# A change to a kernel

A Trainium2 kernel in raw Bass. Each change is traced through the code before it is run; then its result is given, and at the end why.

## The inputs

From the reference program:

~~~python
D_MODEL = 1024
BATCH = 1
SEQ = 1024
DEPTH = 2
DEC_BATCH = 8
DEC_SEQ = 4
PAST_LEN = 4096
PAGE_SIZE = 128
D_HEAD = 64
H_SB = 8
H_DSA = 8
KV_DSA = 2
H_IDX = 8
D_IDX = 64
DSA_TOPK = 256
Q_BLOCK = 128
ROPE_THETA = 10000.0
RK_N = 64
RK_H = D_MODEL // RK_N
RK_DECAY_LORA = 64
RK_AAA_LORA = 64
RK_GATE_LORA = 160
RK_GN_EPS = 64e-5
D_FF = 2816
CONV_W = 3
NORM_EPS = 1e-6
N_ATT_LAYERS = (DEPTH + 1) // 2
N_RWKV_LAYERS = DEPTH // 2
ATT_WIDTH = (H_SB + H_DSA) * D_HEAD
SPLIT_SIZES = (H_SB * D_HEAD, H_SB * D_HEAD, H_SB * D_HEAD,
               H_DSA * D_HEAD, KV_DSA * D_HEAD, KV_DSA * D_HEAD,
               H_IDX * D_IDX, D_IDX, H_IDX)
SPLIT_POINTS = [int(s) for s in np.cumsum(SPLIT_SIZES)[:-1]]
ATT_IN = int(sum(SPLIT_SIZES))
kernel_name = 'sb_dsa_rwkv7_convffn_step'
~~~

The reference program's inputs, by name, type and shape:

~~~text
x_prompt: float32 [1, 1024, 1024]
x_sample: float32 [8, 4, 1024]
cache_sb_k: float32 [1, 320, 128, 8, 64]
cache_sb_v: float32 [1, 320, 128, 8, 64]
cache_dsa_k: float32 [1, 320, 128, 2, 64]
cache_dsa_v: float32 [1, 320, 128, 2, 64]
cache_idx_k: float32 [1, 320, 128, 64]
page_table: int32 [8, 32]
state_wkv: float32 [1, 8, 16, 64, 64]
state_shift: float32 [1, 8, 1024]
state_ffn_conv: float32 [2, 8, 2, 5632]
norm_mix_pre: float32 [2, 1024]
norm_mix_post: float32 [2, 1024]
norm_ffn_pre: float32 [2, 1024]
norm_ffn_post: float32 [2, 1024]
att_w_in: float32 [1, 1024, 2888]
att_w_out: float32 [1, 1024, 1024]
rk_mix: float32 [1, 6, 1024]
rk_w_r: float32 [1, 1024, 1024]
rk_w_k: float32 [1, 1024, 1024]
rk_w_v: float32 [1, 1024, 1024]
rk_w_o: float32 [1, 1024, 1024]
rk_w0: float32 [1, 1024]
rk_w1: float32 [1, 1024, 64]
rk_w2: float32 [1, 64, 1024]
rk_a0: float32 [1, 1024]
rk_a1: float32 [1, 1024, 64]
rk_a2: float32 [1, 64, 1024]
rk_g1: float32 [1, 1024, 160]
rk_g2: float32 [1, 160, 1024]
rk_k_k: float32 [1, 1024]
rk_k_a: float32 [1, 1024]
rk_r_k: float32 [1, 16, 64]
rk_ln_w: float32 [1, 1024]
rk_ln_b: float32 [1, 1024]
ffn_w_up: float32 [2, 1024, 5632]
ffn_conv_w: float32 [2, 3, 5632]
ffn_conv_b: float32 [2, 5632]
ffn_w_down: float32 [2, 2816, 1024]
~~~

## The kernel

This version passes the check below. Parts that the changes do not touch are left out, as marked.

~~~python
from contextlib import ExitStack
import concourse.bass as bass
from concourse import mybir
F32 = mybir.dt.float32
BF16 = mybir.dt.bfloat16
I32 = mybir.dt.int32
ACT = mybir.ActivationFunctionType
ALU = mybir.AluOpType
AX = mybir.AxisListType
P = 128
D = 1024
KD = D // P
SEQ = 1024
NT = SEQ // P
NB, NQ = 8, 4
NS = NB * NQ
# ... lines 17 to 33 left out
        self.eng, self.sem, self.base, self.n, self.start = eng, sem, 0, 0, 0
# ... lines 35 to 54 left out
    def sem(self, name):
        s = self.nc.alloc_semaphore(f"{self.name}_{name}")
        self.sems.append(s)
        return s
# ... lines 59 to 75 left out
    at = t * P // GP * GW + t * P % GP
    return slice(at, at + P)
def batch_cols(b):
    at = b // 2 * GW + GP + b % 2 * NQ
# ... lines 80 to 87 left out
        block = s.block()
# ... lines 89 to 119 left out
        (gained, tabled, followed, squared, rooted, inverted, normed, turned, even_turned, copied, even_copied) = (s.sem(x) for x in (
            "gained", "tabled", "followed", "squared", "rooted", "inverted", "normed", "turned", "even_turned", "copied", "even_copied"))
        block = s.block()
# ... lines 123 to 129 left out
        def _(sp):
            for t in range(NT):
                sp.dma_start(xin(t), x_prompt[0, t * P:(t + 1) * P, :]).then_inc(loaded[t], 16)
            sp.dma_start(xin(NT)[0:NS, :], x_sample.rearrange("b t d -> (b t) d")).then_inc(loaded[NT], 16)
            with nc.allow_non_contiguous_dma(reason="4 KiB of gains, one per partition"):
                sp.dma_start(gcol[:, :], gain.rearrange("(k p) -> p k", p=P)).then_inc(gained, 16)
            for dst_w, dram in follow:
                sp.dma_start(dst_w, dram).then_inc(followed, 16)
            with nc.allow_non_contiguous_dma(reason="1 KiB of page numbers, in the order of the loads"):
                for b in range(NB):
                    half, b4 = b // 4, b % 4
                    dst = K.pages_units[0:1, half * 4 * NPG:(half + 1) * 4 * NPG].rearrange("o (c b u) -> o c b u", b=4, u=4)[:, :, b4, :]
                    sp.dma_start(dst, page_table[b:b + 1, :].rearrange("o (c u) -> o c u", u=4)).then_inc(tabled, 16)
            sp.wait_ge(copied, NT + 1)
            sp.dma_start(K.x_save, xT[:, :, :]).then_inc(K.saved, 16)
            sp.wait_ge(tabled, 16 * NB)
            sp.wait_ge(followed, 16 * len(follow))
# ... lines 147 to 167 left out
        def _(act):
            for t in range(NT + 1):
                n = rows(t)
                act.wait_ge(loaded[t], 16)
                if t >= 2:
                    act.wait_ge(even_turned, t - 1)
                act.activation(xn(t)[0:n, :], xin(t)[0:n, :], ACT.Square, accum_out=scale[0:n, t:t + 1]).then_inc(squared, 1)
                act.wait_ge(squared, t + 1)
                act.activation(scale[0:n, t:t + 1], scale[0:n, t:t + 1], ACT.Sqrt, bias=K.eps[0:n, 0:1], scale=1.0 / D).then_inc(rooted, 1)
                act.wait_ge(turned, t + 1)
                if t < NT:
                    act.activation(xT[:, :, tile_cols(t)], raw[t % 2][:, :, 0:n], ACT.Copy).then_inc(copied, 1)
                else:
                    for k in range(KD):
                        last = act.activation(spread_groups(xT[:, k, :]), raw[t % 2][:, k, 0:n].rearrange("p (g n) -> p g n", g=GROUPS), ACT.Copy)
                    last.then_inc(copied, 1)
        @block.vector
        def _(dve):
            def take(t):
                n = rows(t)
                dve.wait_ge(even_turned, t + 1)
                dve.tensor_tensor(hT[:, :, t * P:t * P + n], even[t % 2][:, :, 0:n], gcol[:, :].unsqueeze(2).to_broadcast([P, KD, n]),
                                  ALU.mult).then_inc(even_copied, 1)
            for t in range(NT + 1):
                n = rows(t)
                dve.wait_ge(rooted, t + 1)
                dve.reciprocal(scale[0:n, t:t + 1], scale[0:n, t:t + 1]).then_inc(inverted, 1)
                if t == 1:
                    dve.wait_ge(gained, 16)
                if t >= 1:
                    take(t - 1)
                dve.wait_ge(inverted, t + 1)
                dve.tensor_scalar(xn(t)[0:n, :], xin(t)[0:n, :], scale[0:n, t:t + 1], None, ALU.mult).then_inc(normed, 1)
            take(NT)
def input_rounds(W, A):
    DHS = bass.ds
    def pair_src(i, base):
        return [(W[:, :, DHS(i * P + base, P)], slice(0, P))]
    def qb_src(i):
        return [(W[:, :, DHS(i * DH + OFF_QB, DH)], slice(0, DH)),
                (W[:, :, DHS(i * DH + OFF_QB + HP * DH, DH)], slice(DH, P))]
    ki = [(W[:, :, OFF_KI:OFF_KI + DH], slice(0, DH)), (W[:, :, OFF_KI:OFF_KI + DH], slice(DH, P))]
    wi = [(W[:, :, OFF_WI:OFF_WI + 8], slice(0, 8))]
    index = [
        (2, lambda i: pair_src(2 * i, OFF_QI), "rope", lambda i: A.qi[:, DHS(2 * i, 1), :],
         lambda i: pair_src(2 * i + 1, OFF_QI), "rope", lambda i: A.qi[:, DHS(2 * i + 1, 1), :]),
        (1, lambda i: ki, "rope", lambda i: A.ki[:, :, :],
         lambda i: wi, "weights", lambda i: A.wi[:, :]),
    ]
    others = [
        (4, lambda i: pair_src(i, 0), "query", lambda i: A.qa[:, DHS(i, 1), :],
         lambda i: pair_src(i, OFF_KA), "copy", lambda i: A.ka[:, DHS(i, 1), :]),
        (4, lambda i: pair_src(i, OFF_VA), "copy", lambda i: A.va[:, DHS(i, 1), :],
         qb_src, "rope", lambda i: A.qb[:, DHS(i, 1), :]),
        (1, lambda i: pair_src(0, OFF_VB), "copy", lambda i: A.vb[:, :, :],
         lambda i: pair_src(0, OFF_KB), "rope", lambda i: A.kb[:, :, :]),
    ]
    return index, others
def stage_project(nc, K, name, rounds, hT, A, w, done_too=None, junk=None):
    with Stage(nc, name) as s:
        cos, sin, half = K.tables
        acc = [s.ps(f"acc{u}", [P, NCH, 512]) for u in range(2)]
        w_loaded = [s.sem(f"w_loaded{u}") for u in range(2)]
        product, taken, steps = s.sem("product"), s.sem("taken"), s.sem("steps")
        search = Threshold(s, junk) if junk is not None else None
        if done_too is not None:
            s.sems.append(done_too)
        block = s.block()
        n_loads = [[len(r[1 + 3 * u](0)) for u in range(2)] for r in rounds]
        @block.sync
        def _(sp):
            sp.sem_inc(w_loaded[0], 16)
            sp.sem_inc(w_loaded[1], 16)
            done = 0
            for n, r in enumerate(rounds):
                for i in range(1 if n == 0 else 0, r[0]):
                    for u in range(2):
                        sp.wait_ge(product, 2 * (done + i) + u - 1)
                        for src, cols in r[1 + 3 * u](i):
                            sp.dma_start(w[u][:, :, cols], src).then_inc(w_loaded[u], 16)
                done += r[0]
            if done_too is not None:
                sp.wait_ge(done_too, 16)
        @block.tensor
        def _(pe):
            done, loads = 0, [0, 0]
            for n, r in enumerate(rounds):
                for i in range(r[0]):
                    for u in range(2):
                        loads[u] += n_loads[n][u]
                        pe.wait_ge(w_loaded[u], 16 * loads[u])
                        if done + i >= 1:
                            pe.wait_ge(taken, 2 * (done + i) + u - 1)
                        m = 8 if r[2 + 3 * u] == "weights" else P
                        for c in range(NCH):
                            for k in range(KD):
                                last = pe.matmul(acc[u][0:m, c, 0:CW], w[u][:, k, 0:m], hT[:, k, c * CW:(c + 1) * CW],
                                                 start=(k == 0), stop=(k == KD - 1))
                        last.then_inc(product, 1)
                done += r[0]
        @block.vector
        def _(dve):
            link = Link(dve, steps)
            kinds = [r[2 + 3 * u] for r in rounds for i in range(r[0]) for u in range(2)]
            room = [2 if kind == "rope" else 4 for kind in kinds]
            asked = done = 0
            for n, r in enumerate(rounds):
                for i in range(r[0]):
# ... lines 276 to 281 stand in the diff
                        if kind == "query":
                            dve.tensor_scalar(dst, chunks(acc[u]), DH ** -0.5, None, ALU.mult).then_inc(taken, 1)
                        elif kind == "copy":
                            dve.tensor_copy(dst, chunks(acc[u])).then_inc(taken, 1)
                        elif kind == "weights":
                            dve.tensor_copy(row3(dst), acc[u][0:8, :, 0:CW]).then_inc(taken, 1)
                        else:
                            dve.tensor_tensor(dst, chunks(acc[u]), row3(cos[:, :]), ALU.mult)
                            for q in range(4):
                                a, b = 32 * q, 32 * (q ^ 1)
                                last = dve.tensor_tensor(row3(half[a:a + 32, :]), acc[u][b:b + 32, :, 0:CW],
                                                         row3(sin[b:b + 32, :]), ALU.mult)
# ... lines 294 to 304 stand in the diff
                search.finish(dve, A.least[:, :])
def stage_rows(nc, K, A, O):
# ... lines 307 to 313 stand in the diff
            for t in range(NT + 1):
# ... lines 315 to 321 stand in the diff
                    pe.transpose(tp[t % 2][0:n, 1, f * P:(f + 1) * P], A.va[:, f, cols], K.ident[:, :])
                pe.transpose(tp[t % 2][0:n, 2, 0:P], A.kb[:, 0, cols], K.ident[:, :])
                pe.transpose(tp[t % 2][0:n, 2, P:2 * P], A.vb[:, 0, cols], K.ident[:, :])
                pe.transpose(tp[t % 2][0:n, 2, 2 * P:2 * P + DH], A.ki[0:DH, 0, cols], K.ident[0:DH, 0:DH]).then_inc(turned, 1)
        @block.vector
        def _(dve):
            for t in range(NT + 1):
                n = P if t < NT else NS
# ... lines 330 to 346 stand in the diff
                    dst = [o[0, 0][rows] for o in (O.sb_k_p, O.sb_v_p, O.dsa_k_p, O.dsa_v_p, O.idx_k_p)]
                    dst = [d.rearrange("t h d -> t (h d)") for d in dst[:4]] + dst[4:]
                else:
                    n = NS
                    dst = [o[0].rearrange("b t h d -> (b t) (h d)") for o in (O.sb_k_s, O.sb_v_s, O.dsa_k_s, O.dsa_v_s)]
                    dst.append(O.idx_k_s[0].rearrange("b t d -> (b t) d"))
                for d, src in zip(dst, (r[0:n, 0, :], r[0:n, 1, :], r[0:n, 2, 0:P], r[0:n, 2, P:2 * P], r[0:n, 2, 256:320])):
                    sp.dma_start(d, src).then_inc(stored[t % 2], 16)
            sp.wait_ge(stored[0], 80 * 5)
            sp.wait_ge(stored[1], 80 * 4)
CHOOSING = [qt for qt in range(NT) if (qt + 1) * P > TOPK]
def index_scores(A, qt):
    at = sum((t + 1) * P for t in CHOOSING if t < qt)
    return A.scores[:, at:at + (qt + 1) * P]
def stage_index_prompt(nc, K, A, free, follow):
    units = [(qt, h) for qt in CHOOSING for h in range(8)]
    with Stage(nc, "index") as s:
        kept = [free[:, i * SEQ:(i + 1) * SEQ] for i in range(3)]
        prod = [s.ps(f"prod{i}", [P, 1024]) for i in range(3)]
        product, relued, weighed, turned, laid, followed = (s.sem(x) for x in ("product", "relued", "weighed", "turned", "laid", "followed"))
        block = s.block()
        @block.sync
        def _(sp):
            for dst_w, dram in follow:
                sp.dma_start(dst_w, dram).then_inc(followed, 16)
            sp.wait_ge(followed, 16 * len(follow))
        @block.tensor
        def _(pe):
            for t in range(NT + 1):
                n = P if t < NT else NS
                last = pe.transpose(prod[2][0:n, t * 8:t * 8 + 8], A.wi[:, t * P:t * P + n], K.ident[0:8, 0:8])
            last.then_inc(turned, 1)
            for u, (qt, h) in enumerate(units):
                if u >= 3:
                    pe.wait_ge(relued, u - 2)
                if u == 2:
                    pe.wait_ge(laid, 2)
                rows = slice((h % 2) * DH, (h % 2) * DH + DH)
                w = (qt + 1) * P
                for a in range(0, w, 512):
                    b = min(a + 512, w)
                    last = pe.matmul(prod[u % 3][:, a:b], A.qi[rows, h // 2, qt * P:(qt + 1) * P], A.ki[rows, 0, a:b],
                                     start=True, stop=True)
                last.then_inc(product, 1)
        @block.scalar
        def _(act):
            for u, (qt, h) in enumerate(units):
                w = (qt + 1) * P
                act.wait_ge(product, u + 1)
                if u >= 3:
                    act.wait_ge(weighed, u - 2)
                act.activation(kept[u % 3][:, 0:w], prod[u % 3][:, 0:w], ACT.Relu).then_inc(relued, 1)
        @block.vector
        def _(dve):
            dve.wait_ge(turned, 1)
            for n, ts in ((P, slice(0, NT)), (NS, slice(NT, NT + 1))):
                dve.tensor_scalar(A.wtok[0:n, ts, :], prod[2][0:n, 0:8 * NT + 8].rearrange("p (t h) -> p t h", h=8)[:, ts, :],
                                  (DH * 8) ** -0.5, None, ALU.mult).then_inc(laid, 1)
            dve.wait_ge(laid, 2)
            for u, (qt, h) in enumerate(units):
                w = (qt + 1) * P
                score = index_scores(A, qt)
                dve.wait_ge(relued, u + 1)
                if h == 0:
                    op = dve.tensor_scalar(score, kept[u % 3][:, 0:w], A.wtok[:, qt, 0:1], None, ALU.mult)
                else:
                    dve.wait_ge(weighed, u)
                    op = dve.scalar_tensor_tensor(out=score, in0=kept[u % 3][:, 0:w], scalar=A.wtok[:, qt, h:h + 1],
                                                  in1=score, op0=ALU.mult, op1=ALU.add)
                op.then_inc(weighed, 1)
                if h == 7:
                    dve.wait_ge(weighed, u + 1)
                    dve.tensor_tensor(score[:, w - P:w], score[:, w - P:w], K.causal[:, :], ALU.add)
class Threshold:
    PER = 3 + len(CHOOSING)
    OPS = 3 + len(CHOOSING) + 31 * PER
    def __init__(self, s, junk):
        self.n, self.junk = len(CHOOSING), junk
        self.found, self.flip, self.cand, self.more = (s.sb(x, [P, self.n], I32) for x in ("found", "flip", "cand", "more"))
        self.count = s.sb("count", [P, self.n])
# ... lines 427 to 433 left out
    def tally(self, dve, A, t, at_least):
        score = index_scores(A, CHOOSING[t])
        at = sum((qt + 1) * P for qt in CHOOSING[:t])
# ... lines 437 to 450 left out
    def advance(self, dve, A, r):
# ... lines 452 to 455 left out
        bit, at = 30 - (r - first) // self.PER, (r - first) % self.PER
# ... lines 457 to 475 left out
def stage_stick_prompt(nc, K, A, oT):
# ... lines 477 to 485 left out
    with Stage(nc, "stick") as s:
# ... lines 487 to 494 left out
        block = s.block()
        @block.tensor
        def _(pe):
# ... lines 498 to 519 left out
            def output(m):
# ... lines 521 to 531 left out
                for par in range(2):
                    last = pe.matmul(bank[par * DH:(par + 1) * DH, c:512], A.vtok[:, lt, i * P + par * DH:i * P + par * DH + DH],
# ... lines 534 to 625 left out
def stage_sparse_prompt(nc, K, A, oT):
# ... lines 627 to 629 left out
    base = [sum(t + 1 for t in range(qt)) for qt in range(NT + 1)]
    with Stage(nc, "sparse") as s:
# ... lines 632 to 639 left out
        tp = s.ps("tp", [P, 2, 512])
# ... lines 641 to 643 left out
        block = s.block()
# ... lines 645 to 653 left out
        def _(pe):
# ... lines 655 to 665 left out
            def turn(n):
# ... lines 667 to 672 left out
                for g in range(2):
                    for r in range(4):
                        last = pe.matmul(tp[:, g, r * P:(r + 1) * P], prob(qt, g * 4 + r)[:, l * P:(l + 1) * P], spread[:, qt % 2, g * 4 + r, :],
                                         start=True, stop=True, skip_group_check=True)
                    last.then_inc(p_turned, 1)
            def output(n):
# ... lines 679 to 683 left out
                for g in range(2):
                    last = pe.matmul(o[qt % 2][g * DH:(g + 1) * DH, :], A.vtok[:, l, 512 + g * DH:512 + (g + 1) * DH], probT[:, n % 2, g, :],
                                     start=l == 0, stop=l == qt, skip_group_check=True)
                last.then_inc(o_ready, 1)
            for qt in range(NT + 1):
                n = base[qt - 1] if qt >= 1 else 0
                end = base[qt] if qt >= 1 else 0
                for p in range(8):
                    if qt < NT:
                        multiply(8 * qt + p)
                    goal = base[qt - 1] + (end - base[qt - 1]) * (p + 1) // 8 if qt >= 1 else 0
                    while n < goal:
# ... lines 696 to 701 left out
        def _(act):
            act.preload_act_table_set("natural_log_exp_and_others")
            def take(n):
# ... lines 705 to 708 left out
                act.activation(probT[:, n % 2, 0, :], tp[:, 0, :], ACT.Copy).then_inc(p_taken_a, 1)
# ... lines 710 to 713 left out
            for qt in range(NT + 1):
                n = base[qt - 1] if qt >= 1 else 0
                end = base[qt] if qt >= 1 else 0
                for p in range(8):
# ... lines 718 to 726 left out
                    goal = base[qt - 1] + (end - base[qt - 1]) * (p + 1) // 8 if qt >= 1 else 0
                    while n < goal:
# ... lines 729 to 735 left out
        def _(dve):
# ... lines 737 to 744 left out
            def take(n):
# ... lines 746 to 748 left out
                dve.tensor_copy(probT[:, n % 2, 1, :], tp[:, 1, :]).then_inc(p_taken_v, 1)
# ... lines 750 to 752 left out
            for qt in range(NT + 1):
# ... lines 754 to 757 left out
                for p in range(8):
# ... lines 759 to 768 left out
                    goal = base[qt - 1] + (end - base[qt - 1]) * (p + 1) // 8 if qt >= 1 else 0
                    while n < goal:
# ... lines 771 to 773 left out
    _, values = nc.values_load_multi_w_load_instructions(
        pages[0:1, bass.ds(at, n)], engines=[eng.engine], min_val=0, max_val=n_pool - 1,
        skip_runtime_bounds_check_because="the load that the page number addresses has its own check against the cache's end")
# ... lines 777 to 796 left out
def stage_stick_sample(nc, K, A, I, O, oT, own):
# ... lines 798 to 812 left out
    with Stage(nc, "sstick") as s:
# ... lines 814 to 824 left out
        osb = A.vtok[:, :, :].rearrange("p t n -> p (t n)")[:, 4608:5120]
        ok, bound = s.sb("ok", [P, 4 * NQ]), s.sb("bound", [P, 4 * NQ])
        row, at_row, col, at_col = s.sb("row", [P, 2], I32), s.sb("at_row", [P, 2]), s.sb("col", [P, 2, 4 * NQ], I32), s.sb("at_col", [P, 2, 4 * NQ])
        best, score = s.sb("best", [NS, 8]), A.score[:, 0:PAST + NQ]
        tp = [s.ps(f"tp{i}", [P, 512]) for i in range(3)]
# ... lines 830 to 840 left out
        block = s.block()
# ... lines 842 to 871 left out
        def _(pool):
            pool.memset(qd[:], 0.0).then_inc(built, 1)
            pool.iota(row[:, 0:1], [[0, 1]], base=0, channel_multiplier=1).then_inc(built, 1)
            pool.iota(row[:, 1:2], [[0, 1]], base=0, channel_multiplier=1).then_inc(built, 1)
            pool.iota(col[:, 0, :].rearrange("p (b t) -> p b t", t=NQ), [[1, 4], [0, NQ]], base=0, channel_multiplier=0).then_inc(built, 1)
            pool.iota(col[:, 1, :].rearrange("p (b t) -> p b t", t=NQ), [[0, 4], [1, NQ]], base=0, channel_multiplier=0).then_inc(built, 1)
        @block.tensor
        def _(pe):
            pe.wait_ge(laid, 8)
            def turn_pages(j):
                p = paged.index(j)
                for i in range(PP):
# ... lines 884 to 887 left out
                    for f in range(HP):
                        last = pe.transpose(tp[t % 3][:, f * P:(f + 1) * P], kring(t % KR)[:, f * P:(f + 1) * P], K.ident[:, :])
# ... lines 890 to 953 left out
        def _(act):
            act.preload_act_table_set("natural_log_exp_and_others")
            def take_keys(j):
                p = paged.index(j)
                for i in range(PP):
# ... lines 959 to 962 left out
                    act.activation(kT[:, p % 2, :, i % 4, (i // 4) * P:(i // 4 + 1) * P], tp[t % 3][:, :].rearrange("p (f n) -> p f n", f=HP),
# ... lines 964 to 975 left out
            for j in range(len(steps)):
                softplus(j)
                ahead = j + 1 < len(steps) and steps[j + 1][1] is not None and j + 1 != paged[0]
                if ahead:
                    p = paged.index(j + 1)
                    for i in range(PP):
# ... lines 982 to 985 left out
                        act.activation(kT[:, p % 2, :, i % 4, (i // 4) * P:(i // 4 + 1) * P],
                                       tp[t % 3][:, :].rearrange("p (f n) -> p f n", f=HP), ACT.Copy).then_inc(kt_ready, 1)
# ... lines 988 to 992 left out
        def _(dve):
            link = Link(dve, chosen)
            dve.wait_ge(built, 5)
            dve.tensor_scalar(row[:, 0:1], row[:, 0:1], 5, None, ALU.logical_shift_right).then_inc(numbered, 1)
            dve.tensor_scalar(row[:, 1:2], row[:, 1:2], NQ - 1, None, ALU.bitwise_and).then_inc(numbered, 1)
            dve.tensor_copy(at_col[:, :, :], col[:, :, :]).then_inc(numbered, 1)
            dve.wait_ge(numbered, 3)
            dve.tensor_copy(at_row[:, :], row[:, :]).then_inc(numbered, 1)
# ... lines 1001 to 1077 left out
def stage_index_sample(nc, K, A, I, own):
# ... lines 1079 to 1087 left out
    with Stage(nc, "sindex") as s:
# ... lines 1089 to 1096 left out
        tp = [s.ps(f"tp{i}", [P, 512]) for i in range(2)]
# ... lines 1098 to 1100 left out
        (built, laid, small, small_taken, steps, turned, copied, product, relued, chunk_done, chunk_taken) = (
            s.sem(x) for x in ("built", "laid", "small", "small_taken", "steps", "turned", "copied", "product",
                               "relued", "chunk_done", "chunk_taken"))
        arrived, tabled = [s.sem(f"arrived{i}") for i in range(NR)], s.sem("tabled")
        block = s.block()
# ... lines 1106 to 1117 left out
        def _(sp):
            for g in range(N):
                load(sp, g, 0, 2 - g % 2)
                if g == 2:
                    with nc.allow_non_contiguous_dma(reason="1 KiB of page numbers, in the order of the loads"):
                        for b in range(NB):
                            dst = K.pages_steps[b // 4].rearrange("o (m b) -> o m b", b=4)[:, :, b % 4]
                            sp.dma_start(dst, I.page_table[b:b + 1, :]).then_inc(tabled, 16)
            sp.wait_ge(tabled, 16 * NB)
            ask_step_keys(nc, sp, K, A, I, own, K.step_keys_in)
        @block.gpsimd
        def _(pool):
            for t in (pick8, pick4):
                pool.memset(t[:], 1.0).then_inc(built, 1)
            pool.memset(wsel[:], 0.0).then_inc(built, 1)
            pool.wait_ge(built, 3)
            for t, pattern, mul in ((pick8, [[-1, 8], [0, NQ]], 1), (pick4, [[0, 8], [-1, NQ]], 1)):
                pool.affine_select(out=t[:], in_=t[:], compare_op=ALU.is_equal, fill=0.0, base=0, pattern=pattern,
                                   channel_multiplier=mul).then_inc(built, 1)
            for g in range(N):
                load(pool, g, 2 - g % 2, 1 + g % 2)
        @block.tensor
        def _(pe):
# ... lines 1141 to 1150 left out
            def turn(g):
                for j in range(4):
# ... lines 1153 to 1156 left out
                    for i in range(2):
                        at = (j % 2 * 2 + i) * P
                        last = pe.transpose(tp[j // 2][:, at:at + P], ring[:, n % NR, 2 * i:2 * i + 2, :].rearrange("p u d -> p (u d)"),
# ... lines 1160 to 1205 left out
        def _(act):
            act.preload_act_table_set("natural_log_exp_and_others")
            def copy_keys(g):
                for j in range(2):
# ... lines 1210 to 1212 left out
                    act.activation(kT[:, g % 2, 2 * j:2 * j + 2, :], tp[j][:, :].rearrange("p (b n) -> p b n", b=2), ACT.Copy).then_inc(copied, 1)
# ... lines 1214 to 1263 left out
def stage_sparse_sample(nc, K, A, I, O, oT):
# ... lines 1265 to 1274 left out
    with Stage(nc, "ssparse") as s:
# ... lines 1276 to 1285 left out
        tp = [s.ps(f"tp{i}", [P, 512]) for i in range(3)]
# ... lines 1287 to 1297 left out
        block = s.block()
# ... lines 1299 to 1323 left out
        def _(sp):
            sp.dma_start(vnew[:, :, :], O.dsa_v_s[0].rearrange("b t g d -> t b (g d)")).then_inc(new_v, 16)
            load_all(sp, 0)
        @block.gpsimd
        def _(pool):
            pool.memset(rep[:], 1.0).then_inc(built, 1)
            pool.memset(qd[:], 0.0).then_inc(built, 1)
            pool.wait_ge(built, 2)
            pool.affine_select(out=rep[:], in_=rep[:], compare_op=ALU.is_equal, fill=0.0, base=0,
                               pattern=[[-NQ, NB], [0, 8], [-1, NQ]], channel_multiplier=1).then_inc(built, 1)
            load_all(pool, 2)
        @block.tensor
        def _(pe):
            pe.wait_ge(built, 3)
            pe.wait_ge(laid, 1)
            def turn(g):
                for b4 in range(4):
# ... lines 1341 to 1347 left out
                    for u in range(G):
                        last = pe.transpose(tp[n % 3][:, u * P:(u + 1) * P], kring(n % KR)[:, u, :], K.ident[:, :])
# ... lines 1350 to 1441 left out
        def _(act):
            act.preload_act_table_set("natural_log_exp_and_others")
            def copy_keys(g):
                for b4 in (0, 2):
# ... lines 1446 to 1449 left out
                    act.activation(kT[:, g % 2, b4, :], tp[n % 3][:, :], ACT.Copy).then_inc(copied[0], 1)
# ... lines 1451 to 1481 left out
        def _(dve):
# ... lines 1483 to 1527 left out
            def copy_keys(g):
                for b4 in (1, 3):
# ... lines 1530 to 1533 left out
                    dve.tensor_copy(kT[:, g % 2, b4, :], tp[n % 3][:, :]).then_inc(copied[1], 1)
# ... lines 1535 to 1558 left out
class Lead:
    def __init__(self, keep=None, mix=None, rows=None):
        self.keep, self.mixing, self.rows, self.parts = keep, mix, rows, NCH
    def allocate(self, s):
        if self.keep:
            self.stored, self.turned, self.copied = s.sem("kept_stored"), s.sem("kept_turned"), s.sem("kept_copied")
            if self.keep[2] is not None:
                if self.rows is None:
                    self.rows = s.sb("kept_rows", [NS, D])
                self.tp = s.ps("kept_tp", [NS, KD, P])
        if self.mixing:
            self.mixed = s.sem("mixed")
    def store(self, act):
        if self.keep:
            src, dram, dram_new = self.keep
            act.dma_start(dram, src[:, :, :]).then_inc(self.stored, 16)
            if dram_new is not None:
                act.wait_ge(self.copied, 1)
                act.dma_start(dram_new, self.rows[:, :]).then_inc(self.stored, 16)
    def stores_done(self, act):
        if self.keep:
            act.wait_ge(self.stored, 16 if self.keep[2] is None else 32)
    def turn(self, pe, K):
        if self.keep and self.keep[2] is not None:
            for k in range(KD):
                last = pe.transpose(self.tp[:, k, :], self.keep[0][:, k, SEQ:T], K.ident[:, :])
            last.then_inc(self.turned, 1)
    def copy(self, dve):
        if self.keep and self.keep[2] is not None:
            dve.wait_ge(self.turned, 1)
            dve.tensor_copy(self.rows[:, :], self.tp[:, :, :].rearrange("p k n -> p (k n)")).then_inc(self.copied, 1)
# ... lines 1590 to 1607 left out
        product, taken, followed = s.sem("product"), s.sem("taken"), s.sem("followed")
# ... lines 1609 to 1611 left out
        block = s.block()
# ... lines 1613 to 1631 left out
        def _(act):
            lead.store(act)
            lead.stores_done(act)
        @block.tensor
        def _(pe):
            lead.turn(pe, K)
            with pe.Fori(0, n // per) as i:
                for u in range(per):
                    pe.wait_ge(w_loaded[u], 16 * n_loads * (i + 1))
                    pe.wait_ge(taken, per * i + u + 1)
                    for c in range(NCH):
                        for k in range(kt):
                            if u == 0:
                                lead.mixed_part(pe, c, k)
                            last = pe.matmul(acc[u][:, c, 0:CW], w[u][:, k, :], src[:, k, c * CW:(c + 1) * CW],
                                             start=(k == 0), stop=(k == kt - 1))
                    last.then_inc(product, 1)
        @block.vector
        def _(dve):
            dve.sem_inc(taken, per)
            lead.mix(dve)
            lead.copy(dve)
            with dve.Fori(0, n // per) as i:
                for u in range(per):
                    dve.wait_ge(product, per * i + u + 1)
                    out = dst[:, bass.ds(per * i + u, 1), :].rearrange("p o (c n) -> p (o c) n", c=NCH)
                    dve.tensor_copy(out, chunks(acc[u])).then_inc(taken, 1)
# ... lines 1659 to 1663 left out
    S = w[HP * P:].rearrange("(g r d) n -> g d r n", g=2, r=HP)
# ... lines 1665 to 1673 left out
        self.loaded, self.turned, self.taken = s.sem("taps_loaded"), s.sem("taps_turned"), s.sem("taps_taken")
# ... lines 1675 to 1690 left out
class Ends:
# ... lines 1692 to 1694 left out
    def allocate(self, s):
        self.turned, self.taken, self.stored = s.sem("ends_turned"), s.sem("ends_taken"), s.sem("ends_stored")
# ... lines 1697 to 1708 left out
    def store(self, act):
        act.wait_ge(self.taken, KF)
        for i in range(2):
            at = slice(i * D_FF, (i + 1) * D_FF)
            act.dma_start(self.out_p.rearrange("b w n -> (b w) n")[:, at], self.rows[i][0:2, :]).then_inc(self.stored, 16)
            act.dma_start(self.out_s.rearrange("b w n -> (b w) n")[:, at], self.rows[i][2:18, :]).then_inc(self.stored, 16)
OUT_WIDTHS = (352, 352, 208, 144)
def stage_out(nc, K, name, src, loads, dst, x, x_old, gain, gain_next, first, first_here, taps, follow, save):
# ... lines 1717 to 1721 left out
    with Stage(nc, name) as s:
# ... lines 1723 to 1737 left out
        block = s.block()
        def width(c):
            return OUT_WIDTHS[c]
        def cols(c):
            at = sum(OUT_WIDTHS[:c])
# ... lines 1743 to 1937 left out
        block = s.block()
# ... lines 1939 to 2126 left out
def stage_ffn_down(nc, K, name, w_down, hidden, dst, x, x_saved, gain, gain_next, ends, spare_w, spare_s, late):
# ... lines 2128 to 2130 left out
    with Stage(nc, name) as s:
        a11, a12, a21, a22 = down_quarters(x)
        free = x[:, :, :].rearrange("p k t -> p (k t)")
        at = 4 * DOWN_K * P
# ... lines 2135 to 2145 left out
        bank = {n: acc[:, i, 0:DOWN_HALF] for i, n in enumerate("abcd")}
# ... lines 2147 to 2155 left out
        block = s.block()
# ... lines 2157 to 2269 left out
        def _(act):
# ... lines 2271 to 2282 left out
            for m, (c, q) in enumerate(STEPS):
# ... lines 2284 to 2289 left out
                if m == 1:
                    act.wait_ge(ends.stored, 64)
# ... lines 2292 to 2315 left out
        def _(dve):
# ... lines 2317 to 2392 left out
            for m, (c, q) in enumerate(STEPS):
# ... lines 2394 to 2405 left out
                if m == 1:
                    dve.wait_ge(ends.stored, 64)
# ... lines 2408 to 2451 left out
        self.nc, self.K, self.I, self.O, self.layer = nc, K, I, O, layer
# ... lines 2453 to 2462 left out
        I, layer = self.I, self.layer
# ... lines 2464 to 2467 left out
        nc, K, I, O, layer = self.nc, self.K, self.I, self.O, self.layer
# ... lines 2469 to 2478 left out
def stage_y(nc, K, name, x, out_p, out_s):
    with Stage(nc, name) as s:
        rows = s.sb("rows", [P, 2, D])
        news = s.sb("news", [P, KD, NS])
        tp = [s.ps(f"tp{i}", [P, KD, P]) for i in range(2)]
        turned, taken, packed = s.sem("turned"), s.sem("taken"), s.sem("packed")
        stored = [s.sem(f"stored{i}") for i in range(2)]
        block = s.block()
        @block.tensor
        def _(pe):
            for t in range(NT + 1):
                n = P if t < NT else NS
                if t >= 2:
                    pe.wait_ge(taken, t - 1)
                if t == NT:
                    pe.wait_ge(packed, KD)
                for k in range(KD):
                    cols = x[:, k, tile_cols(t)] if t < NT else news[:, k, :]
                    last = pe.transpose(tp[t % 2][0:n, k, :], cols, K.ident[:, :])
                last.then_inc(turned, 1)
        @block.vector
        def _(dve):
            for k in range(KD):
                dve.tensor_copy(news[:, k, :].rearrange("p (g n) -> p g n", g=GROUPS), spread_groups(x[:, k, :])).then_inc(packed, 1)
            for t in range(NT + 1):
                n = P if t < NT else NS
                dve.wait_ge(turned, t + 1)
                if t >= 2:
                    dve.wait_ge(stored[t % 2], 16 * (t // 2))
                dve.tensor_copy(rows[0:n, t % 2, :], tp[t % 2][0:n, :, :].rearrange("p k n -> p (k n)")).then_inc(taken, 1)
        @block.sync
        def _(sp):
            for t in range(NT + 1):
                sp.wait_ge(taken, t + 1)
                if t < NT:
                    sp.dma_start(out_p[0, t * P:(t + 1) * P, :], rows[:, t % 2, :]).then_inc(stored[t % 2], 16)
                else:
                    sp.dma_start(out_s.rearrange("b t d -> (b t) d"), rows[0:NS, t % 2, :]).then_inc(stored[t % 2], 16)
            sp.wait_ge(stored[0], 80)
            sp.wait_ge(stored[1], 64)
# ... lines 2519 to 2527 left out
def stage_receptance(nc, K, I, x, h, xx, z, V, E, B, prev, O, w_r, spare_w, x_save, w_next):
# ... lines 2529 to 2533 left out
    with Stage(nc, "vec") as s:
# ... lines 2535 to 2542 left out
        tp, tq = small[:, 0:n_vec * KD], small[:, 128:128 + KD * NB].rearrange("p (k n) -> p k n", k=KD)
# ... lines 2544 to 2546 left out
        (loaded, turned, vectors_taken, taken, picked, stored, product, evacuated, kept, followed) = (s.sem(n) for n in (
            "loaded", "turned", "vectors_taken", "taken", "picked", "stored", "product", "evacuated", "kept", "followed"))
        w_loaded = [s.sem(f"w_loaded{n}") for n in range(KD)]
        block = s.block()
# ... lines 2551 to 2556 left out
        def _(pool):
            wide = B[0:16, :, :].rearrange("p k (q n) -> p (k q) n", q=2)
            pool.memset(B[0:16, :, :], 1.0).then_inc(made, 1)
            pool.wait_ge(made, 1)
            pool.affine_select(out=wide, in_=wide, compare_op=ALU.is_equal, fill=0.0, base=0,
                               pattern=[[-1, 16], [0, DH]], channel_multiplier=1).then_inc(made, 1)
        @block.sync
        def _(sp):
# ... lines 2565 to 2575 left out
            sp.dma_start(O.shift_p[0], last_row[0:1, :]).then_inc(stored, 16)
            sp.dma_start(O.shift_s[0], last_row[1:1 + NB, :]).then_inc(stored, 16)
            sp.wait_ge(stored, 32)
# ... lines 2579 to 2581 left out
        def _(pe):
            pe.wait_ge(loaded, 16 * (len(src) + 1))
            pe.transpose(tp, rows[:, :], K.ident[0:n_vec * KD, 0:n_vec * KD])
# ... lines 2585 to 2607 left out
        def _(act):
# ... lines 2609 to 2612 left out
            act.activation(V[:, :, :].rearrange("p j k -> p (j k)"), tp, ACT.Copy)
# ... lines 2614 to 2675 left out
        loaded, product, taken, followed = s.sem("loaded"), s.sem("product"), s.sem("taken"), s.sem("followed")
        lead.parts = 2 if paired else NCH
        lead.allocate(s)
        block = s.block()
# ... lines 2680 to 2683 left out
        def _(dve):
            lead.mix(dve)
            lead.copy(dve)
        @block.sync
        def _(sp):
            for dst_w, dram in copies:
                sp.dma_start(dst_w, dram).then_inc(loaded, 16)
            for dst_w, dram in follow:
                sp.dma_start(dst_w, dram).then_inc(followed, 16)
            if follow:
                sp.wait_ge(followed, 16 * len(follow))
# ... lines 2695 to 2773 left out
def stage_key_projection(nc, K, V, E, B, m, h, xx, z, x, w_k, first, spare_rows, S):
# ... lines 2775 to 2781 left out
    with Stage(nc, "rk") as s:
# ... lines 2783 to 2786 left out
        total, tp = s.ps("total", [P, 512]), s.ps("tp", [NS, 4, P])
# ... lines 2788 to 2790 left out
        (mixed, product, taken, squared, summed, rooted, steps, inverted, kf_half, kf_made, kk_made, bb_made, spread_made, turned, row_taken,
         stored) = (s.sem(n) for n in (
             "mixed", "product", "taken", "squared", "summed", "rooted", "steps", "inverted", "kf_half", "kf_made", "kk_made", "bb_made",
             "spread_made", "turned", "row_taken", "stored"))
# ... lines 2795 to 2798 left out
        block = s.block()
# ... lines 2800 to 2802 left out
        def _(sp):
            def store_kf(half):
                ks = slice(half * 4, half * 4 + 4)
                sp.wait_ge(kf_made, 4 * half + 4)
                sp.dma_start(S.kf[:, ks, :], kf[:, ks, :]).then_inc(stored, 16)
            def store_removed(k):
                sp.wait_ge(kk_made, k + 1)
                sp.dma_start(S.kk[:, k, :], kk[:, k, :]).then_inc(stored, 16)
# ... lines 2811 to 2823 left out
            sp.wait_ge(stored, 16 * (KD + 2))
# ... lines 2825 to 2827 left out
        def _(pe):
# ... lines 2829 to 2838 left out
            def turn(n):
# ... lines 2840 to 2846 left out
                for k4 in range(4):
                    k = half * 4 + k4
                    cols = bb_new[:, k, :] if src is bb_new else src[:, k, SEQ:T]
                    last = pe.transpose(tp[:, k4, :], cols, K.ident[:, :])
# ... lines 2851 to 2877 left out
        def _(act):
# ... lines 2879 to 2881 left out
            def take_rows(n):
# ... lines 2883 to 2886 left out
                act.activation(spare_rows[n % 4], tp[:, :, :].rearrange("p k n -> p (k n)"), ACT.Copy).then_inc(row_taken, 1)
# ... lines 2888 to 2959 left out
def stage_recurrence(nc, K, I, S, O, yrow, y, scratch):
    H = 16
    C2 = 2 * CHUNK
    with Stage(nc, "scan") as s:
# ... lines 2964 to 2991 left out
        (masks, built, rate_ready, ready, r_ready, summed, exped, prepped, turned, copied, made, masked, om_ready, level0, tt0, tm0, tm0_copied, x_made,
         x_copied, t_made, updated, k_made, k_copied, w_made, w_copied_a, w_copied_v, g_made, g_taken, inside, z_made, z_done, y_copied,
         s_turned, s_taken, stored) = (s.sem(x) for x in (
             "masks", "built", "rate_ready", "ready", "r_ready", "summed", "exped", "prepped", "turned", "copied", "made", "masked", "om_ready", "level0",
             "tt0", "tm0", "tm0_copied", "x_made", "x_copied", "t_made", "updated", "k_made", "k_copied", "w_made", "w_copied_a",
             "w_copied_v", "g_made", "g_taken", "inside", "z_made", "z_done", "y_copied", "s_turned", "s_taken", "stored"))
        block = s.block()
# ... lines 2999 to 3005 left out
        def sample_done(t):
            return sum(sample_share(i, slot) for i in range(t + 1) for slot in range(NLV))
# ... lines 3008 to 3023 left out
        def _(sp):
# ... lines 3025 to 3044 left out
            sp.dma_start(O.wkv_p[0, 0].rearrange("h i j -> i h j"), out.rearrange("p (h j) -> p h j", h=H)).then_inc(stored, 16)
            sp.wait_ge(stored, 16)
# ... lines 3047 to 3577 left out
        block = s.block()
        @block.gpsimd
        def _(pool):
            fill_halves(pool, halves, filled)
            pool.wait_ge(filled, 3)
            pool.memset(eps[:, :], 64e-5).then_inc(filled, 1)
        @block.sync
        def _(sp):
            sp.dma_start(rows[:, :], yrow).then_inc(row_loaded, 16)
            for q in range(4):
                ks = slice(2 * q, 2 * q + 2)
                sp.dma_start(r[:, ks, :], S.r[:, ks, :]).then_inc(rk_loaded[q], 16)
                sp.dma_start(kf[:, ks, :], S.kf[:, ks, :]).then_inc(rk_loaded[q], 16)
            for q in range(4):
                ks = slice(2 * q, 2 * q + 2)
                sp.dma_start(v[:, ks, :], S.v[:, ks, :]).then_inc(loaded[q], 16)
                sp.dma_start(g[:, ks, :], S.g[:, ks, :]).then_inc(loaded[q], 16)
            for dst_w, dram in follow:
                sp.dma_start(dst_w, dram).then_inc(followed, 16)
            sp.wait_ge(followed, 16 * len(follow))
# ... lines 3598 to 3633 left out
        def _(act):
            act.wait_ge(filled, 4)
            for k in range(KD):
                act.wait_ge(centred, k + 1)
                if k >= 2:
                    act.wait_ge(sq_summed, k - 1)
                act.activation(row3(square[:, k % 2, :]), chunks(mid[k % 2]), ACT.Square).then_inc(squared, 1)
                act.activation(row3(y[:, k, :]), chunks(mid[k % 2]), ACT.Copy).then_inc(moved, 1)
            act.wait_ge(sq_summed, KD)
            act.activation(rstd[0:96, :], power[0:96, 0:CW], ACT.Sqrt, bias=eps[0:96, 0:1], scale=1.0 / DH).then_inc(rooted, 1)
            act.wait_ge(summed, KD)
            act.activation(bonus[0:96, :], dot[0:96, 0:CW], ACT.Copy).then_inc(bonus_taken, 1)
# ... lines 3646 to 3690 left out
    S = Names()
    S.r, S.rate, S.kk, S.bb, S.kf, S.v, S.g, S.x = (
        nc.dram_tensor(f"s_{n}", (P, KD, T), F32).ap() for n in ("r", "rate", "kk", "bb", "kf", "v", "g", "x"))
    S.new = {n: nc.dram_tensor(f"s_{n}_new", (NS, D), F32).ap() for n in ("r", "rate", "kk", "bb", "kf", "v")}
# ... lines 3695 to 3734 left out
def build(nc, I, O, K):
# ... lines 3736 to 3738 left out
    with ctx:
# ... lines 3740 to 3745 left out
        with ExitStack() as att:
# ... lines 3747 to 3758 left out
            A.vtok = sb(att, "vtok", [P, NT, 640])
            A.scores = sb(att, "scores", [P, sum((qt + 1) * P for qt in CHOOSING)])
            spare = A.vtok[:, :, :].rearrange("p t n -> p (t n)")
# ... lines 3762 to 3781 left out
            A.score = A.vtok[0:NS, :, :].rearrange("p t n -> p (t n)")
# ... lines 3783 to 3837 left out
    I, O, K = Names(), Names(), Names()
# ... lines 3839 to 3842 left out
     I.rk_r_k, I.rk_ln_w, I.rk_ln_b, I.ffn_w_up, I.ffn_conv_w, I.ffn_conv_b, I.ffn_w_down) = (aps[n] for n in NAMES)
# ... lines 3844 to 3849 left out
~~~

## The check

Each version is built for the chip and then run in the instruction-level simulator with its race detector on. The run must end, and the outputs must be finite and agree with the reference within bounds. A version can fail by a data race, a semaphore race, a deadlock, NaN or inf, wrong values, a read of memory that it has not written, or a refusal by the build. The simulator fills memory that was never written with NaN and refuses most reads of bytes that still belong to an earlier tile.

## Change 1, to the kernel above

~~~diff
--- before.py
+++ after.py
@@ -276,6 +276,11 @@
                     for u in range(2):
                         at = 2 * (done + i) + u
                         kind, dst = r[2 + 3 * u], r[3 + 3 * u](i)
+                        if search:
+                            goal = Threshold.OPS * sum(room[:at + 1]) // sum(room)
+                            while asked < goal:
+                                search.advance(dve, A, asked)
+                                asked += 1
                         dve.wait_ge(product, at + 1)
                         if kind != "weights":
                             dst = dst.rearrange("p o (c n) -> p (o c) n", c=NCH)
@@ -294,11 +299,6 @@
                             link(last)
                             dve.sem_inc(taken, 1)
                             link(dve.tensor_tensor(dst, dst, row3(half[:, :]), ALU.add))
-                        if search:
-                            goal = Threshold.OPS * sum(room[:at + 1]) // sum(room)
-                            while asked < goal:
-                                search.advance(dve, A, asked)
-                                asked += 1
                 done += r[0]
             if search:
                 assert asked == Threshold.OPS
@@ -307,7 +307,7 @@
     with Stage(nc, "rows") as s:
         row = [s.sb(f"row{i}", [P, 3, 512]) for i in range(2)]
         tp = [s.ps(f"tp{i}", [P, 3, 512]) for i in range(2)]
-        turned, taken, stored, stepped = s.sem("turned"), s.sem("taken"), [s.sem(f"stored{i}") for i in range(2)], s.sem("stepped")
+        turned, taken_v, taken_a, stored = s.sem("turned"), s.sem("taken_v"), s.sem("taken_a"), [s.sem(f"stored{i}") for i in range(2)]
         block = s.block()
         @block.tensor
         def _(pe):
@@ -315,7 +315,8 @@
                 n = P if t < NT else NS
                 cols = slice(t * P, t * P + n)
                 if t >= 2:
-                    pe.wait_ge(taken, 3 * (t - 1))
+                    pe.wait_ge(taken_v, 3 * (t - 1))
+                    pe.wait_ge(taken_a, 2 * (t - 1))
                 for f in range(HP):
                     pe.transpose(tp[t % 2][0:n, 0, f * P:(f + 1) * P], A.ka[:, f, cols], K.ident[:, :])
                 for f in range(HP):
@@ -330,17 +331,25 @@
                 dve.wait_ge(turned, t + 1)
                 if t >= 2:
                     dve.wait_ge(stored[t % 2], 80 * (t // 2))
-                dve.tensor_copy(row[t % 2][0:n, 0, :], tp[t % 2][0:n, 0, :]).then_inc(taken, 1)
-                dve.tensor_copy(row[t % 2][0:n, 1, :], tp[t % 2][0:n, 1, :]).then_inc(taken, 1)
-                dve.tensor_copy(row[t % 2][0:n, 2, 0:320], tp[t % 2][0:n, 2, 0:320]).then_inc(taken, 1)
-                dve.wait_ge(taken, 3 * t + 3)
+                dve.tensor_copy(row[t % 2][0:n, 1, :], tp[t % 2][0:n, 1, :]).then_inc(taken_v, 1)
+                dve.tensor_copy(row[t % 2][0:n, 2, 0:320], tp[t % 2][0:n, 2, 0:320]).then_inc(taken_v, 1)
                 if t < NT:
-                    dve.tensor_copy(A.vtok[:, t, 0:512], row[t % 2][:, 1, :])
-                    dve.tensor_copy(A.vtok[:, t, 512:640], row[t % 2][:, 2, P:2 * P]).then_inc(stepped, 1)
+                    dve.tensor_copy(A.vtok[:, t, 512:640], tp[t % 2][:, 2, P:2 * P]).then_inc(taken_v, 1)
+        @block.scalar
+        def _(act):
+            for t in range(NT + 1):
+                n = P if t < NT else NS
+                act.wait_ge(turned, t + 1)
+                if t >= 2:
+                    act.wait_ge(stored[t % 2], 80 * (t // 2))
+                act.activation(row[t % 2][0:n, 0, :], tp[t % 2][0:n, 0, :], ACT.Copy).then_inc(taken_a, 1)
+                if t < NT:
+                    act.activation(A.vtok[:, t, 0:512], tp[t % 2][:, 1, :], ACT.Copy).then_inc(taken_a, 1)
         @block.sync
         def _(sp):
             for t in range(NT + 1):
-                sp.wait_ge(taken, 3 * t + 3)
+                sp.wait_ge(taken_v, 3 * t + 2)
+                sp.wait_ge(taken_a, 2 * t + 1)
                 r = row[t % 2]
                 if t < NT:
                     n, rows = P, slice(t * P, (t + 1) * P)
~~~

### Trace

1. Inventory, in diff order.
 - `stage_project`, vector: the `search.advance` loop moves from after each unit's evacuation to before `dve.wait_ge(product, at + 1)`. It touches `junk`, the search's own tiles, `A.scores` and the count `asked`.
 - `stage_rows`, declarations: `taken` and `stepped` go; `taken_v` and `taken_a` arrive.
 - Tensor: one wait becomes two, `3 * (t - 1)` and `2 * (t - 1)`.
 - Vector: the copy of plane 0 goes, and so does the self-wait on `taken`. `A.vtok[:, t, 512:640]` is now read from `tp` plane 2.
 - Scalar, new: plane 0 of `tp` to `row`, plane 1 of `tp` to `A.vtok[:, t, 0:512]`.
 - Sync: waits `3 * t + 2` and `2 * t + 1`.

2. Does the search keep its total? `goal` depends only on `at`. At the last unit `sum(room[:at + 1]) == sum(room)`, so `goal == OPS` and the assertion holds. Each step still runs exactly once, in order.

3. Does the search lose an ordering? With S for search and E for evacuation, the old stream is E0 S0 E1 S1 ... and the new one is S0 E0 S1 E1 .... S1 still directly follows E0, as S0 did. S0 now runs before product 0. It reads scores from an earlier stage and writes `junk` plus its own tiles. The printed evacuation writes `dst` and `half`, neither of which is a printed input of the search. The bodies of `advance` and `finish` are left out. `finish` now follows E_last, with the last search step further away than before. Nothing printed breaks here.

4. Can the move deadlock? `advance` is issued on DVE before a product wait, and PE needs `taken` from the previous unit's evacuation. For unit 2, PE waits for `taken >= 1`, which E0 gave before S1. The search only delays it. No printed wait in this loop makes the search depend on a later product.

5. `taken_v` counts. For t = 0..7 the DVE increments three times: plane 1, plane 2, vtok tail. At t = 8 it increments twice. PE at t = 2 needs 3, which is all of t = 0; at t = 5 it needs 12, t = 0..3; at t = 8 it needs 21, t = 0..6. Sync at t = 0 needs 2, both row copies; at t = 4 it needs 14 = 12 + 2; at t = 8 it needs 26 = 24 + 2, exactly the total. One FIFO engine makes all the increments, so the order within the count is fixed.

6. `taken_a` counts. For t = 0..7 ACT increments twice, at t = 8 once, total 17. PE at t = 2 needs 2; at t = 8 it needs 14, which covers t = 0..6. Sync at t = 0 needs 1, the plane-0 row; at t = 4 it needs 9; at t = 8 it needs 17, and the last vtok write (16) is covered too. No hang and no early reuse of a `tp` tile.

7. Row reuse. Both engines wait `stored[t % 2] >= 80 * (t // 2)` from t = 2. Each trip posts 5 DMAs × 16 = 80. At t = 2 the value 80 means that trip 0 has landed; at t = 8, 320 means trips 0, 2, 4, 6. Trip t = 4 cannot be stored before both engines fill it, so those increments cannot mix into the t = 2 count. The final waits 400 and 320 match five even and four odd trips.

8. Does removing `dve.wait_ge(taken, 3 * t + 3)` expose a read after write? The old vtok copies read `row`, just written by the same engine. The new ones read `tp`, written by PE and covered by `turned >= t + 1`. That need is gone. The values are the same: plane 1 columns 0:512 are `va`, plane 2 columns 128:256 are `vb`.

9. Operand legality. ACT reads PSUM fp32 and writes SBUF fp32 with shapes [n, 512] on both sides. For t < NT, n is 128, so the unsliced partitions match. At t = 8 only 32 partitions are read, and PE wrote those. `row` plane 2 copies 0:320, all of it transposed: 0:128, 128:256, 256:320.

10. PSUM banks. `tp[i]` is [P, 3, 512] fp32, 6 KiB per partition: three banks each, plane equals bank. Trip 0 uses planes 0, 1, 2 of `tp[0]`; both readers are released by the same `turned` value.
 - DVE order: plane 1 (`row[t % 2][0:n, 1, :]`), plane 2, plane 2.
 - ACT order: plane 0, then plane 1 (`A.vtok[:, t, 0:512], tp[t % 2][:, 1, :]`).
 Is the plane-1 pair ordered? ACT waits only for `turned` and `stored`, never `taken_v`; DVE never waits for `taken_a`. So no.

11. Can they overlap in time? By the errata-adjusted costs in the Trainium skill's "VectorE: DVE Perf Modes", ACT's plane-0 copy takes about (172 + 512) / 1.2 = 570 ns, and DVE's plane-1 copy about (120 + 512) / 0.96 = 658 ns. With a common start ACT enters plane 1 near 570 ns, while DVE is still reading it. For t < NT both read all four quadrants. The same meeting is possible in trips 1, 4 and 7; t = 8 has no ACT read of plane 1.

12. Are two reads harmless? The Trainium skill's "PSUM — Partial Sum Buffer" says no: ScalarE and VectorE reading one bank and quadrant together raise `PSUM_COLLISION`, reads against reads included, and colliding readers mostly get wrong data. The passing version had DVE alone reading `tp`. Whether the detector counts a read pair that only shares a bank is not printed.

13. PE against the readers: at t = 1 PE writes `tp[1]` while both read `tp[0]`, disjoint banks. Return to `tp[0]` at t = 2 is held by both waits of steps 5 and 6.

14. Weighing. Counts, row reuse, vtok sources and the search move all close on printed lines. The one unclosed place is PSUM plane 1 of `tp[t % 2]`, read by DVE and ACT with nothing between them, from trip 0 on. The forecast is a bank conflict, with doubt left only over whether a pair of reads is reported.

Verdict before the run: it fails with a data race (chance of passing: 36 in 100).

### Result

The version failed with a data race.

~~~text
PsumBankConflict: PSUM bank conflict (core 0): Activation READ(rows_tp0) and the earlier DVE READ(rows_tp0) both use PSUM bank 1, partitions 0-31, and nothing orders them: the earlier instruction is DVE instruction #447 and engine Activation is only synchronized with DVE instructions through #446.
Prior Instruction I-2329 : DVE TensorCopy wait:S[rows_turned]>=1 out=[dt.float32@rows_row0_set+512:[[1536, 128], [1, 512]]] in=[dt.float32@rows_tp0_set+512:[[1536, 128], [1, 512]]]  update:S[rows_taken_v]++1
Current Instruction I-2374 : ACT Activation out=[dt.float32@vtok_set:[[5120, 128], [1, 512]]] in=[dt.float32@rows_tp0_set+512:[[1536, 128], [1, 512]], 0, 1, 0] func=ActivationFunctionType.Copy  update:S[rows_taken_a]++1
~~~

## Trying a fix

Step 10 found it: Activation I-2374 and DVE I-2329 read bank 1 of `rows_tp0` behind the same `turned`, and ACT is synchronized only through DVE #446, not #447. ACT's plane-1 read must wait for DVE's plane-1 increment, number `3 * t + 1` of `taken_v`.

~~~diff
--- before.py
+++ after.py
@@ -345,4 +345,5 @@
                 act.activation(row[t % 2][0:n, 0, :], tp[t % 2][0:n, 0, :], ACT.Copy).then_inc(taken_a, 1)
                 if t < NT:
+                    act.wait_ge(taken_v, 3 * t + 1)
                     act.activation(A.vtok[:, t, 0:512], tp[t % 2][:, 1, :], ACT.Copy).then_inc(taken_a, 1)
         @block.sync
~~~

Trips 0..7 each add three to `taken_v`, plane 1 first, so the wait covers exactly the DVE read. DVE needs nothing from ACT's plane-1 read of the same trip, so no cycle arises; PE's `taken_a` wait orders the next use of that `tp`. No other bank is shared by the two readers. What remains is a fault hidden in a later stage, including values from the moved search, whose body is left out. Chance of passing: 90 in 100.

The patched version passed the check.

The run confirms that the bank conflict is gone and no other fault shows; the patched version was not run on a chip. The patch cures the fault and gives up only the overlap of the two plane-1 reads. The cause's "must wait" is too strong: for `t < NT`, DVE's plane-1 copy could instead wait for `taken_a >= 2 * t + 2`. The moved search, its body left out, passed only together with the rest.

## Why change 1 failed

Two engines on one PSUM bank and quadrant must be ordered, even when both only read. The rule comes from the message and the Trainium skill's "PSUM — Partial Sum Buffer". Before the change DVE alone read `tp`, so no two engines read one bank of it.

By that page a chip is harmed when the reads overlap: read against read raises `PSUM_COLLISION` and mostly returns wrong data. This kernel's overlap on a chip is not run.

The trace in hindsight. Step 10 decided it, and step 12 supplied the rule for reads. Recounted, 3 × 8 + 2 = 26 for `taken_v`, 2 × 8 + 1 = 17 for `taken_a`, and 400 and 320 for `stored` all hold. One sentence of step 4 is loose: PE waits for the evacuation of the unit two before, as the step's own example for unit 2 shows, and not of the previous unit; its conclusion holds. The doubt in steps 12 and 14, whether a pair of reads is reported, is settled: it is. Step 3 left open the unprinted bodies of `advance` and `finish`, so step 14 says too much when it counts the search move among what closes on printed lines. The patched version keeps the moved search and passes, so the simulator raises nothing there. The trace named no second fault, and the run showed none.

To carry over. When PSUM evacuation is split between ScalarE and VectorE under one ready semaphore, list the bank and quadrant of every read on each engine; a quadrant of a bank that both read needs an ordering, even if neither writes it.
